# A change to a kernel

A Trainium2 kernel in raw Bass. Each change is traced through the code before it is run; then its result is given, and at the end why.

## The inputs

From the reference program:

~~~python
D_MODEL = 1024
BATCH = 1
SEQ = 256
DEPTH = 2
CTX_LEN = 256
GRID_W = 64
MLA_HEADS = 8
QK_NOPE_DIM = 64
QK_ROPE_DIM = 32
QK_HEAD_DIM = QK_NOPE_DIM + QK_ROPE_DIM
V_HEAD_DIM = 64
Q_LORA_RANK = 256
KV_LORA_RANK = 128
MLA_OUT = MLA_HEADS * V_HEAD_DIM
CONV_DIM = 512
CONV_K = 3
IN_SPLITS = [Q_LORA_RANK,
             Q_LORA_RANK + KV_LORA_RANK,
             Q_LORA_RANK + KV_LORA_RANK + QK_ROPE_DIM,
             Q_LORA_RANK + KV_LORA_RANK + QK_ROPE_DIM + CONV_DIM,
             Q_LORA_RANK + KV_LORA_RANK + QK_ROPE_DIM + 2 * CONV_DIM]
D_IN = Q_LORA_RANK + KV_LORA_RANK + QK_ROPE_DIM + 3 * CONV_DIM
KV_COL_START = Q_LORA_RANK
KV_COL_END = Q_LORA_RANK + KV_LORA_RANK + QK_ROPE_DIM
MIX_WIDTH = MLA_OUT + CONV_DIM
D_FF = 2816
N_MOD = 9
ROPE_BASE = 10000.0
EPS = 1e-6
Q_BLOCK = 128
ATTN_SCALE = 1.0 / math.sqrt(QK_HEAD_DIM)
HEAD_DIM = 64
ROPE_THETA = 10000.0
NEG_INF = -1e30
NA_HEADS = 8
NA_WIN_H = 8
NA_WIN_W = 16
DIFF_HEADS = 4
SWA_BLOCK = 128
def setup_inputs(seed=0):
    out = dict(first_inputs(seed))
    for name, value in second_inputs(seed + 1).items():
        if name != "x":
            out[name + "_2"] = value
    return out
def setup_inputs(seed=0):
    import zlib
    import numpy as np
    out = dict(_drawn_inputs(seed))
    spreads = {}
    factors = {'ctx': 3.274,
     'b_ada': 2.979,
     'q_norm_w': 8.0,
     'kv_norm_w': 8.0,
     'norm1_g_2': 5.319,
     'norm2_g_2': 4.097,
     'na_rpb_2': 8.0,
     'diff_lambda_2': 4.436,
     'diff_subln_g_2': 4.998,
     'swa_sink_2': 8.0}
    for name, (base, spread) in spreads.items():
        noise = np.random.default_rng([zlib.crc32(name.encode()), seed]).standard_normal(out[name].shape)
        drawn = base * np.exp(spread * noise) if base else spread * noise
        out[name] = __import__('jax').numpy.asarray(drawn.astype(out[name].dtype))
    for name, factor in factors.items():
        out[name] = (out[name] * factor).astype(out[name].dtype)
    return out
~~~

## The kernel

This version passes the check below. Parts that the changes do not touch are left out, as marked.

~~~python
from contextlib import ExitStack
from functools import lru_cache
import concourse.bass as bass
import numpy as np
from concourse import mybir
F32 = mybir.dt.float32
F32R = mybir.dt.float32r
U32 = mybir.dt.uint32
BF16 = mybir.dt.bfloat16
ALU = mybir.AluOpType
ACT = mybir.ActivationFunctionType
AX = mybir.AxisListType.X
P = 128
D = 1024
KC = D // P
TL, TC = 256, 256
T = TL + TC
LAT, CTX = slice(0, TL), slice(TL, T)
# ... lines 19 to 31 left out
MODS = 2 * (MOD1 + MOD2) * KC
# ... lines 33 to 42 left out
PH, NKEYS, TOPK = 8, 128, 16
# ... lines 44 to 49 left out
SLOTS = 8
UNIT = 2048
BANKS = 8
PAIRS = NKEYS // 2
# ... lines 54 to 58 left out
OUT_BANKS = 6
X_BANKS = ((0, 1), (6, 7))
WORK = 22016
def param_layout():
    sizes = dict(
# ... lines 64 to 66 left out
        ident=P, norm_w=2 * 3 * KC, b_ada=2 * MOD1 * KC, b_mod=2 * MOD2 * KC, cond1=KC * 2)
    at, out = 0, {}
# ... lines 69 to 72 left out
def streams():
# ... lines 74 to 76 left out
    peer = lambda l: [(f"peer_q_{l}", 8, UNIT), (f"peer_keys_{l}", 1, UNIT), (f"up_{l}", PAIRS, UNIT), (f"down_{l}", PAIRS, UNIT)]
# ... lines 78 to 80 left out
ORDER = {0: (3, 2, 0, 1), 1: (0, 1)}
# ... lines 82 to 88 left out
def routing_units(l):
    tile, between, blocks = (16, 2, DENSE[0] // BLOCK) if l == 0 else (28, 4, DENSE[1] // BLOCK)
    first = tile * len(ORDER[l])
# ... lines 92 to 97 left out
def routing_panels(l):
    tiles, gates, rest = routing_units(l)
    keys, picks, up, p = [0], {}, {}, 4
# ... lines 101 to 121 left out
def picked_unit(place):
    kind, k, c = place
# ... lines 124 to 144 left out
def row_before(q):
    before = [k for k in range(q) if row_buffer(k) == row_buffer(q)]
    return (before[-1] if before else None), len(before)
@lru_cache(maxsize=None)
def gathered_behind(q):
    before = row_before(q)[0]
# ... lines 151 to 166 left out
def pool_splits(l, gates, n):
    before = 0 if l == 0 else NKEYS - len(split_beside(0))
# ... lines 169 to 176 left out
class Plan:
    def __init__(self):
# ... lines 179 to 203 left out
        for l, name in ((0, "even"), (1, "odd")):
# ... lines 205 to 213 left out
            keys, picks, up, behind = routing_panels(l)
            tiles = routing_units(l)[0]
            for j in range(len(tiles)):
                self.key_unit[l, j] = self.use(name, f"peer_keys_{l}", 0, UNIT, 16 + keys[j] + 3)
                first = 0 if j == 0 else tiles[j - 1][keys_at(l, j - 1)] // 2
# ... lines 219 to 227 left out
    def ffn(self, name, n, l):
        self.panel0[name], self.in_unit[name], self.out_unit[name] = self.panels, [], []
        self.mod_unit[name] = [[] for _ in range(FC + KC)]
        def mods(slot):
# ... lines 232 to 250 left out
        self.eng, self.sem, self.n = eng, sem, 0
# ... lines 252 to 260 left out
    at, out = 0, []
    for first, last, width in PAIR_BLOCKS:
# ... lines 263 to 268 left out
def spread(ap, axis, n):
    ap = ap.unsqueeze(axis)
    return ap.to_broadcast([n if i == axis else s for i, s in enumerate(ap.shape)])
def build(nc, d, out_dram, stop=None):
    plan = Plan()
    lay, n_params = param_layout()
    with ExitStack() as ctx:
        sb = lambda name, shape: ctx.enter_context(nc.sbuf_tensor(name, shape, F32))
        sem = lambda name: ctx.enter_context(nc.semaphore(name))
# ... lines 278 to 280 left out
        def high_low(name, shape, at, floats=0):
            return nc.alloc_sbuf_tensor_at(name, shape, F32R, offset=at + 4 * floats)
        ring, ring_at = placed("weight_ring", [P, SLOTS, UNIT])
# ... lines 284 to 290 left out
        mods = sb("mods", [P, MODS, 2])
# ... lines 292 to 300 left out
        ps = [ctx.enter_context(nc.psum_tensor(f"bank{b}", [P, 512], F32)) for b in range(BANKS)]
# ... lines 302 to 322 left out
        ident, iota = param("ident"), param("iota")
# ... lines 324 to 327 left out
        square_sum, norm_scale, table_out = small[:, 56:60], small[:, 60:64], small[:, 15:16]
# ... lines 329 to 333 left out
        slot_full = [sem(f"slot_full{s}") for s in range(SLOTS)]
        panel_done = sem("panel_done")
# ... lines 336 to 341 left out
        rows_gathered = [sem(f"rows_gathered{b}") for b in range(2 * ROW_BUFFERS + 1 + LATE_BUFFERS)]
        picked_done, picked_gelu, picked_turned = sem("picked_done"), sem("picked_gelu"), sem("picked_turned")
        rows_summed = sem("rows_summed")
        squares_ready, root_ready, scaled_ready = sem("squares_ready"), sem("root_ready"), sem("scaled_ready")
# ... lines 346 to 351 stand in the diff
        values_half = sem("values_half")
        parts_rounded, parts_split = sem("parts_rounded"), sem("parts_split")
# ... lines 354 to 360 stand in the diff
        lora_ready, conv_input, conv_ready = sem("lora_ready"), sem("conv_input"), sem("conv_ready")
        scores_done, max_ready, exp_done = sem("scores_done"), sem("max_ready"), sem("exp_done")
        probs_turned, turned_copied = sem("probs_turned"), sem("turned_copied")
# ... lines 364 to 378 left out
        final_added, final_weighted, final_squared, final_bias = (sem(f"final_{n}") for n in ("added", "weighted", "squared", "bias"))
# ... lines 380 to 383 left out
        for l in range(2):
            m1 = lambda v, l=l: mod1[:, l, v * KC:(v + 1) * KC, :]
            last = TL if l == 1 else T
# ... lines 387 to 393 left out
        for l, name in ((0, "even"), (1, "odd")):
            m2 = lambda v, l=l: mod2[:, l, v * KC:(v + 1) * KC, :]
            last = TL if l == 1 else T
            stages.append(("norm", f"{name}_norm", dict(t=T, gain=gain2[:, l, 0], shift=m2(0))))
            stages.append((name, name, dict(t=last, gate=m2(2))))
            stages.append(("norm", f"peer_norm_{l}", dict(t=last, gain=gain2[:, l, 1], shift=m2(3))))
            stages.append(("peer", f"peer_{l}", dict(t=last, l=l, gate=m2(5))))
        if stop is not None:
            stages = stages[:stop]
        norm_of = {}
        for i, (kind, name, s) in enumerate(stages):
            if kind in ("norm", "final"):
                before = stages[i - 1][0]
                s["order"] = (2, 3, 4, 5, 7, 6, 0, 1) if name == "odd_norm" else tuple(range(KC))
# ... lines 408 to 419 stand in the diff
        h_high = high_low("h_high", [P, KC, T], work_at, high_at)
        in_high = high_low("in_high", [P, 2, UNIT], work_at, high_at + KC * T)
        assert high_at + KC * T + 2 * UNIT <= WORK
# ... lines 423 to 499 left out
        def parts_order(name):
            pairs, before = parts_of(name)
# ... lines 502 to 593 left out
        def unit_high(name, k):
            if k == 2:
                return third_high["even" if name == "even" else name[:3]][:, :]
            return high_of(name)[1][:, k % 2, :]
        def units_rounded(name, k):
            return at[name]["rounds"] - at[name]["normed"] // KC + max(k, 1) + 1
        def weight_unit(name, s, k):
            if name[:3] == "ffn":
                return plan.in_unit[name][k]
            first = dict(mix="in_{}", even="even_in", odd="odd_in", peer="peer_q_{}")[name.split("_")[0]]
            return plan.unit0[first.format(s.get("l"))] + k
        def squares_of(name, s, k):
            if s["before"] in ("mods", "final"):
                return h[:, k, :]
            if s["pooled"]:
                at_k = (0, T, gelu_at, gelu_at + T, gelu_at + 2 * T, T, gelu_at, gelu_at + T)[k]
                return work[:, at_k:at_k + T]
            if not s["joined"]:
                t = s.get("t", TL)
                return work[:, k % (2 * T // t) * t:k % (2 * T // t) * t + t]
            if k in (0, KC - 1):
                return h[:, KC - 1, :] if s["before"] == "ffn" else work[:, 0:T]
            return ps[4 + k % 2][:, :] if s["before"] == "ffn" else work[:, (1 + k % 2) * T:(2 + k % 2) * T]
# ... lines 617 to 680 left out
        for kind, name, s in stages:
# ... lines 682 to 687 left out
        at = {}
        for i, (kind, name, s) in enumerate(stages):
            at[name] = dict(counts)
            at[name]["stage"] = i
            if kind == "mods":
                counts["mod"] += len(s["rounds"])
            if kind in ("norm", "final"):
                counts["norm"] += 1
                counts["square"] += KC
# ... lines 697 to 702 stand in the diff
            if kind in ("ffn", "mix", "even", "odd", "peer"):
                counts["added"] += KC
                counts["rounds"] += dict(ffn=FC, mix=8, even=12, odd=6, peer=8)[kind]
            if kind == "ffn":
                counts["ffn"] += 1
            if kind == "mix":
                counts["square"] += 3
                counts["root"] += 2
# ... lines 711 to 722 left out
                counts["ptile"] += nt
                counts["rtile"] += DENSE[s["l"]] // P
# ... lines 725 to 733 left out
        def _(sp):
            first = lay["ident"][0]
            sp.dma_start(params[:, first:], d["params"][:, first:]).then_inc(params_loaded, 16)
            sp.dma_start(x[:, :, LAT], d["x"]).then_inc(x_loaded, 16)
            sp.dma_start(x[:, :, CTX], d["ctx"]).then_inc(x_loaded, 16)
            names = [name for _, name, _ in stages]
            last_panel = [last for *_, last in plan.loads]
            def load(u):
# ... lines 742 to 746 left out
                sp.dma_start(ring[:, u % SLOTS, 0:w], d[stream][index]).then_inc(slot_full[u % SLOTS], 16)
            def peer_loads(name, l, t):
                nt, b0, t0, p0 = t // P, at[name]["peer"], at[name]["ptile"], plan.panel0[name]
# ... lines 750 to 815 left out
            while u < len(plan.loads) and plan.loads[u][0] in names:
                name = plan.loads[u][0]
                if u == plan.in_unit["ffn1_0"][2]:
                    sp.dma_start(params[:, 0:first], d["params"][:, 0:first]).then_inc(tables_loaded, 16)
# ... lines 820 to 825 left out
                if u == plan.in_unit["ffn2_1"][0] and "final1" in names:
                    sp.wait_ge(normed, at["mix_1"]["normed"])
                    sp.dma_start(x[:, :, CTX], d["ctx_2"]).then_inc(ctx2_loaded, 16)
# ... lines 829 to 840 left out
        def barrier(eng, me, k, wait=True):
# ... lines 842 to 846 left out
        def _(pe):
            mm = nc.tensor.matmul
            def full(u):
                pe.wait_ge(slot_full[u % SLOTS], 16 * (u // SLOTS + 1))
            def block_of(u, j, width=P):
                return ring[:, u % SLOTS, j * width:(j + 1) * width]
            def panel(bank, u, j0, src, cols, n=KC):
                for kc in range(n):
                    i = mm(ps[bank][:, 0:cols], block_of(u, j0 + kc), src[:, kc, 0:cols], start=kc == 0, stop=kc == n - 1)
                i.then_inc(panel_done, 1)
            def first_products(name, s, blocks):
# ... lines 858 to 869 stand in the diff
                        for bank, k, j0, cols in blocks:
                            mm(ps[bank][:, 0:cols], w_high[:, k, w(j0 + kc - 1)], h_low[:, kc - 1, 0:cols], start=False, stop=False)
                for bank, k, j0, cols in blocks:
                    pe.wait_ge(in_split, r0 + k + 1)
                    slot = weight_unit(name, s, k) % SLOTS
                    for kc in range(KC):
                        i = mm(ps[bank][:, 0:cols], ring_low[:, slot, w(j0 + kc)], high[:, kc, 0:cols], start=False, stop=kc == KC - 1)
# ... lines 877 to 894 left out
            def mods_stage(name, s):
                norm = norm_of[name][1]
                pe.wait_ge(cond_ready, 1)
                pe.wait_ge(rows_copied, 1)
                for kc in range(KC):
                    if kc == FIRST_SUMS:
                        pe.wait_ge(squares_ready, KC)
# ... lines 902 to 904 left out
                        i.then_inc(summed, KC)
                    if kc == FIRST_SCALE:
                        scale_columns(0, norm)
                    mod_unit(plan.unit0["mods"] + kc, kc)
                for k in range(len(EARLY)):
                    turn_rows(name, k)
            def keep_busy(bank, n):
                for _ in range(n):
                    mm(ps[bank][:, 0:TL], ident, param("cos1"), start=True, stop=True)
            def scale_columns(k, s):
                pe.wait_ge(inverse_ready, k + 1)
# ... lines 916 to 921 stand in the diff
                    pe.wait_ge(squares_ready, q0 + k + 1)
                    i = mm(ps[bank][:, 0:cols], ones[:], src, start=k == 0, stop=k == len(srcs) - 1)
                i.then_inc(panel_done, 1)
            def sums(name, s, k):
                q, t = at[name]["square"] + k, s.get("t", TL)
                pe.wait_ge(squares_ready, q + 1)
                for tt in range(t // P):
                    i = mm(ps[s["sum_bank"]][:, tt:tt + 1], squares_of(name, s, k)[:, tt * P:tt * P + P], ones[:, 0:1],
                           start=k == 0 and tt == 0, stop=k == KC - 1, skip_group_check=True)
                i.then_inc(summed, 1)
            def sums_behind(name, k):
                if name in norm_of and 0 <= k < KC:
                    sums(*norm_of[name], k)
            def joined_sums(name):
                if name not in norm_of:
                    return
                name, s = norm_of[name]
# ... lines 939 to 953 stand in the diff
                for k in (KC - 2, 0, KC - 1):
                    if k:
                        pe.wait_ge(squares_ready, q + k + 1)
                    else:
                        pe.wait_ge(squares_pooled, POOLED)
                    for tt in range(T // P):
                        i = mm(ps[s["sum_bank"]][:, tt:tt + 1], squares_of(name, s, k)[:, tt * P:tt * P + P], ones[:, 0:1],
                               start=k == KC - 2 and tt == 0, stop=k == KC - 1, skip_group_check=True)
                    i.then_inc(summed, 1)
            def norm_stage(name, s):
                if s["before"] == "mods":
                    return
                if s["before"] == "final":
                    for k in range(KC):
                        sums(name, s, k)
                scale_columns(at[name]["norm"], s)
                keep_busy(s["sum_bank"], 3 if s.get("t", TL) == TL else 5)
            def ffn_stage(name, s):
                t, f0, o0, r0 = s["t"], at[name]["ffn"] * FC, at[name]["ffn"] * KC, at[name]["rounds"]
                def gate_up(u, f):
                    pe.wait_ge(pair_free, f0 + f + 3)
                    pe.wait_ge(in_split, r0 + f + 1)
                    for m in range(2):
                        for kc in range(KC):
                            w = slice((m * KC + kc) * P, (m * KC + kc + 1) * P)
                            o = split_product(ps[2 * (f % 2) + m][:, 0:t], unit_high(name, f)[:, w], ring_low[:, u % SLOTS, w],
# ... lines 980 to 986 left out
                for dc in range(KC):
                    if dc == 2:
                        pe.wait_ge(pair_free, f0 + FC + 4)
                    if dc >= 4:
                        pe.wait_ge(x_added, at[name]["added"] + dc - 3)
# ... lines 992 to 1003 left out
            def out_product(name, t):
# ... lines 1005 to 1020 left out
                for dc in range(KC):
                    if dc >= 2:
                        pe.wait_ge(proj_split, b0 + dc + 1)
                    if dc >= OUT_BANKS:
                        pe.wait_ge(x_added, at[name]["added"] + dc - OUT_BANKS + 1)
                    product(dc, range(KC - late, KC) if dc < 2 else range(KC)).then_inc(panel_done, 1)
                joined_sums(name)
            def attention(name, beside_first_scores=lambda: None):
                jobs, dsts, subs = job_lists[name]
                n, m0, ns = 2 * len(jobs), at[name]["tile"], len(subs)
                def scores(i):
# ... lines 1032 to 1034 left out
                    mm(ps[m % 4][:, 0:j["nk"]], j["q"][q], j["k"], start=True, stop=True).then_inc(scores_done, 1)
                def turn(i):
# ... lines 1037 to 1069 left out
                def turn_inverses(p):
                    pe.wait_ge(inverses_ready, 2 * (at[name]["out"] + p - ns) + 2)
                    for t in range(2):
                        inv = row_inv[:, inverses_of(name, p, t)]
                        for k in range(2):
                            o = mm(ps[6 + p % 2][HD * k:HD * k + HD, TL + t * P:TL + t * P + P], inv[:, k:k + 1].to_broadcast([P, HD]),
                                   ident, start=True, stop=True)
# ... lines 1077 to 1114 left out
            def h_projections(name, s, specs, p=0):
# ... lines 1116 to 1121 left out
                for k, j0, cols in specs:
                    pe.wait_ge(bank_free, f0 + p - 3)
                    pe.wait_ge(in_split, r0 + k + 1)
# ... lines 1125 to 1132 left out
            def value_rows(name, s, k0, width, p, tiles, half=None, bank0=None):
# ... lines 1134 to 1138 left out
                for k in range(k0, k0 + KC // per):
                    pe.wait_ge(in_split, r0 + k + 1)
# ... lines 1141 to 1203 left out
            def peer_stage(name, s):
                l, t, f0 = s["l"], s["t"], at[name]["free"]
                t0, r0 = at[name]["ptile"], at[name]["rtile"]
# ... lines 1207 to 1302 left out
                def last_pair():
# ... lines 1304 to 1316 left out
                    for i, dc in enumerate((2, 3, 4, 5, 7, 6, 0, 1)):
# ... lines 1318 to 1321 left out
                        nc.tensor.transpose(ps[dc][:, picked_tokens], picked_sum[:, dc, :], ident).then_inc(picked_turned, 1)
# ... lines 1323 to 1357 left out
        def _(act):
            A = nc.scalar.activation
            def round_unit(name, s, k):
                u = weight_unit(name, s, k)
                act.wait_ge(slot_full[u % SLOTS], 16 * (u // SLOTS + 1))
                if name == "even" and k == 10:
                    act.wait_ge(values_half, 1)
# ... lines 1365 to 1377 stand in the diff
                        act.wait_ge(summed, at[name]["summed"] + k - 2 * T // t + 1)
                    if s["joined"] and k == KC - 1:
# ... lines 1380 to 1385 stand in the diff
                    square(*norm_of[name], k)
            def load_roots(name):
                wait_for(act, table_ready, at[name]["norm"] - ("final1" in at and at[name]["stage"] > at["final1"]["stage"]))
                A(table_out, eps[:, 0:1], ACT.Sqrt).then_inc(table_ready, 1)
            def norm_stage(name, s):
                t, tiles = s.get("t", TL), slice(0, s.get("t", TL) // P)
                if s["before"] == "final":
                    for k in range(KC):
                        square(name, s, k)
                if s["before"] != "mods":
# ... lines 1396 to 1408 stand in the diff
                        i.then_inc(normed, 1)
                        act.wait_ge(normed, at[name]["normed"] + kc + 1)
                        A(high[:, kc, 0:t], h[:, kc, 0:t], ACT.Copy).then_inc(h_rounded, 1)
                    round_unit(*s["next"], 2)
            def ffn_stage(name, s):
                t, f0, p0 = s["t"], at[name]["ffn"] * FC, plan.panel0[name]
                o0, q0 = at[name]["ffn"] * KC, p0 + 2 * FC
                def round_out(v):
                    u = plan.out_unit[name][v]
                    act.wait_ge(slot_full[u % SLOTS], 16 * (u // SLOTS + 1))
# ... lines 1419 to 1423 left out
                    A(out_part(v), ring[:, u % SLOTS, 0:FH * P], ACT.Copy).then_inc(out_rounded, 1)
                def round_chunk(f):
# ... lines 1426 to 1431 left out
                    A(ffn_high(f)[:, 0:t], ffn_hidden[:, f, 0:t], ACT.Copy).then_inc(ffn_rounded, 1)
# ... lines 1433 to 1466 left out
            def round_part(name, kc):
                w = T if name in ("mix_0", "even") else TL
                A(parts_high[name][:, kc, 0:w], h[:, kc, 0:w], ACT.Copy).then_inc(parts_rounded, 1)
            def round_proj(name, dc):
                u = proj_unit(name, dc)
                act.wait_ge(slot_full[u % SLOTS], 16 * (u // SLOTS + 1))
                if dc >= proj_buffers(name):
                    act.wait_ge(panel_done, proj_panel(name) + dc - proj_buffers(name) + 1)
                A(proj_weights(name, dc), ring[:, u % SLOTS, dc % 2 * D:dc % 2 * D + D], ACT.Copy).then_inc(proj_rounded, 1)
# ... lines 1476 to 1484 left out
            def attention(name):
# ... lines 1486 to 1509 left out
                def copy_inverses(p):
# ... lines 1511 to 1513 left out
                    A(rows_of(name)[:, p % 2].rearrange("p a b -> p (a b)"), ps[6 + p % 2][:, TL:2 * TL], ACT.Copy).then_inc(inverses_copied, 1)
                def copy_sub(q):
                    r = turns_before_sub(name, q)
                    act.wait_ge(probs_turned, r + 1)
                    A(subs[q], ps[4 + r % 2][:, 0:2 * P], ACT.Copy, scale=sub_gain).then_inc(turned_copied, 1)
# ... lines 1519 to 1524 left out
                pairs, before = parts_of(name)
# ... lines 1526 to 1561 left out
            def mix_stage(name, s):
# ... lines 1563 to 1565 left out
                for c, (src, cols, p) in enumerate(((mla_cq[:, 0], t, 0), (mla_cq[:, 1], t, 1), (mla_ckv, T, 2))):
                    act.wait_ge(bank_free, f0 + p + 1)
                    A(mla_sq[:, c, 0:cols], src[:, 0:cols], ACT.Square).then_inc(squares_ready, 1)
# ... lines 1569 to 1616 left out
            def peer_stage(name, s):
# ... lines 1618 to 1620 left out
                keys, picked, up, behind = routing_panels(l)
# ... lines 1622 to 1639 left out
                def copy_gates(q):
# ... lines 1641 to 1643 left out
                    for c in range(2 * (q % 2), 2 * (q % 2) + 2):
                        act.wait_ge(gates_done, 4 * (g0 + b) + c + 1)
                        A(gate_tile[:, b % 2, :, 4 * c:4 * c + 4], ps[KEY_BANK + c][:, :].rearrange("p (t k) -> p k t", k=P),
                          ACT.Copy).then_inc(gates_copied, 1)
# ... lines 1648 to 1663 left out
                for j, units in enumerate(tiles):
# ... lines 1665 to 1678 left out
                    A(routed[:, :, tt * P:tt * P + P], ps[TURN_BANK][:, 0:3 * P].rearrange("p (a b) -> p a b", b=P),
                      ACT.Copy).then_inc(routed_copied, 1)
# ... lines 1681 to 1695 left out
                def round_pair(m):
                    u = ud + m
                    act.wait_ge(slot_full[u % SLOTS], 16 * (u // SLOTS + 1))
                    if m >= 2:
                        act.wait_ge(panel_done, q0 + m - 1)
                    for k in (1, 0):
                        A(down_high[:, m % 2, k, :], ring[:, u % SLOTS, k * D:k * D + D], ACT.Copy).then_inc(down_rounded, 1)
                def round_hidden(m, k):
                    act.wait_ge(hidden_made, e0 + 2 * m + k + 1)
                    A(hidden_parts(l, m, k)[0], gelu_in(l, m, k), ACT.Copy).then_inc(hidden_rounded, 1)
# ... lines 1706 to 1712 left out
                for m in range(1, PAIRS):
# ... lines 1714 to 1720 left out
                    if l == 1 and m == 10:
                        act.wait_ge(gate_spread, 1)
                        for k in range(2):
                            A(gate_row[:, half_cols(k)], ps[k][:, :], ACT.Copy).then_inc(gate_copied, 1)
# ... lines 1725 to 1732 left out
            def mods_stage(name, s):
# ... lines 1734 to 1736 left out
                A(h[:, :, :], x[:, :, :], ACT.Square).then_inc(squares_made, 1)
                act.wait_ge(summed, KC)
# ... lines 1739 to 1746 left out
        def _(dve):
# ... lines 1748 to 1751 left out
            def take_rounds(name, rounds, first=0):
                for k, r in enumerate(rounds, first):
# ... lines 1754 to 1757 left out
                    V.tensor_tensor(tiles(mods[:, chunks, :]),
                                    ps[5 + m % 2][:, :].rearrange("p (c j r) -> p j c r", j=TILES, r=32)[:, :, :, 0:2],
                                    tiles(spread(bias_all[:, chunks], 2, 2)), ALU.add).then_inc(mods_ready, 1)
            def mods_stage(name, s):
# ... lines 1762 to 1765 left out
                V.tensor_tensor(h[:, 0, :], h[:, 0, :], h[:, 1, :], ALU.add).then_inc(squares_ready, KC)
                dve.wait_ge(root_ready, 1)
                V.reciprocal(norm_scale, square_sum).then_inc(inverse_ready, 1)
                dve.wait_ge(panel_done, p0 + FIRST_SCALE + 1)
                r = ps[norm_of[name][1]["scale_bank"]][:, 0:T]
                for kc in range(KC):
                    V.tensor_tensor(h[:, kc, :], x[:, kc, :], r, ALU.mult).then_inc(scaled_ready, 1)
# ... lines 1773 to 1779 left out
            def mod_sums(name, slot):
                for u in plan.mod_unit[name][slot]:
                    chunk = PER_ROUND * len(EARLY) + 2 * (plan.mod_read[u] - 1)
                    dve.wait_ge(slot_full[u % SLOTS], 16 * (u // SLOTS + 1))
                    dve.wait_ge(cond_ready, 2 if chunk < 2 * MOD1 * KC else 3)
                    for c in range(2):
                        w = ring[:, u % SLOTS, c * D:c * D + D]
                        wait_for(dve, products_made, 2 * (plan.mod_read[u] - 1) + c)
                        V.scalar_tensor_tensor(mod_product, w, 1.0, cond_rows[:, 0, :], ALU.mult, ALU.mult,
                                               accum_out=mods[:, chunk + c, 0:1]).then_inc(products_made, 1)
# ... lines 1790 to 1795 left out
            def half_gate(l, n):
                gate = mod1[:, l, (3 * n + 2) * KC:(3 * n + 3) * KC, :]
# ... lines 1798 to 1818 left out
            def attention_params():
                dve.wait_ge(lam_exps, 1)
                link(V.tensor_tensor(lam_tmp[:, 4:5], lam_tmp[:, 3:4], lam_tmp[:, 2:3], ALU.subtract))
                steps.count(V.tensor_scalar(neg_lam, lam_tmp[:, 4:5], -LAM_INIT, None, ALU.add))
                steps.count(V.tensor_scalar(sub_gain, param("subln"), 1.0 - LAM_INIT, None, ALU.mult))
# ... lines 1824 to 1838 stand in the diff
            def split_chunk(name, kc, t):
                dve.wait_ge(h_rounded, at[name]["normed"] - KC + kc + 1)
                V.tensor_tensor(h_low[:, kc, 0:t], h[:, kc, 0:t], high_of(name)[0][:, kc, 0:t].bitcast(F32), ALU.subtract)\
                    .then_inc(h_split, 1)
            def norm_stage(name, s):
                t, tiles = s.get("t", TL), s.get("t", TL) // P
# ... lines 1845 to 1858 stand in the diff
                        if kc >= 2:
                            split_chunk(s["next"][0], kc - 2, t)
                        if kc == 5:
                            split_unit(*s["next"], 1)
                    split_chunk(s["next"][0], KC - 2, t)
                    split_chunk(s["next"][0], KC - 1, t)
                    split_unit(*s["next"], 2)
                else:
# ... lines 1867 to 1878 stand in the diff
                    t, total = s.get("t", TL), squares_of(name, s, 0)
                    dve.wait_ge(squares_ready, at[name]["square"] + k + 1)
                    wait_for(dve, squares_added, at[name]["joined"] + k - 1)
                    V.tensor_tensor(total[:, 0:t], total[:, 0:t], squares_of(name, s, k)[:, 0:t], ALU.add).then_inc(squares_added, 1)
            def ffn_stage(name, s):
# ... lines 1884 to 1916 left out
                for dc in range(KC):
                    if dc + 1 < KC:
                        split_out(2 * dc + 2)
                    if name == "ffn2_1" and dc == 0:
                        add_biases(len(plan.mod_read), trunk, MODS)
# ... lines 1922 to 1928 stand in the diff
                    if name == "ffn1_0" and dc == KC - 2:
                        add_biases(sum(BESIDE[name]), MOD1 * KC - 2 * BESIDE[name][1], MOD1 * KC)
                        norm_gains(0, [], [2])
# ... lines 1932 to 1934 left out
            def split_part(name, kc):
                w = T if name in ("mix_0", "even") else TL
                dve.wait_ge(parts_rounded, at[name]["parts"] + parts_order(name).index(kc) + 1)
                V.tensor_tensor(h_low[:, kc, 0:w], h[:, kc, 0:w], parts_high[name][:, kc, 0:w].bitcast(F32), ALU.subtract)\
                    .then_inc(parts_split, 1)
            def split_proj(name, dc):
                slot, w = proj_unit(name, dc) % SLOTS, slice(dc % 2 * D, dc % 2 * D + D)
                dve.wait_ge(proj_rounded, at[name]["parts"] + dc + 1)
                V.tensor_tensor(ring_low[:, slot, w], ring[:, slot, w], proj_weights(name, dc).bitcast(F32), ALU.subtract)\
                    .then_inc(proj_split, 1)
            def add_outs(name, gate, t):
# ... lines 1946 to 1952 stand in the diff
                jobs, dsts, subs = job_lists[name]
                n, m0, ns = 2 * len(jobs), at[name]["tile"], len(subs)
                def maximum(i):
# ... lines 1956 to 1972 left out
                def join_probs(i):
                    m, nk = m0 + i, jobs[step_at(i)[0]]["nk"]
                    k, first, second = m % 8, probs[:, (m - 1) % 4, 0:nk], probs[:, m % 4, 0:nk]
# ... lines 1976 to 1979 left out
                    V.scalar_tensor_tensor(first, second, factor, first, ALU.mult, ALU.add).then_inc(probs_joined, 1)
# ... lines 1981 to 2000 left out
                pairs, before = parts_of(name)
# ... lines 2002 to 2046 left out
            def mix_stage(name, s):
# ... lines 2048 to 2058 left out
                V.tensor_tensor(mla_kpe[pe_rows, LAT], a[pe_rows], b[pe_rows], ALU.add).then_inc(bank_free, 1)
# ... lines 2060 to 2087 left out
                for c in range(2):
                    p = 18 + c
                    arrived(name, p)
                    if t == T:
                        dve.wait_ge(context_copied, at[name]["context"] + c + 1)
# ... lines 2093 to 2106 left out
            def rotated_chunks(name, s, p, dst, chunks, ctx_too, scale=1.0):
                last = 9 if name == "even" else 5
                for c in range(chunks):
# ... lines 2110 to 2113 left out
                    V.tensor_tensor(dst[:, c, LAT], a, b, ALU.add).then_inc(bank_free, 1)
# ... lines 2115 to 2184 left out
            def peer_stage(name, s):
# ... lines 2186 to 2194 left out
                b0, e0, r0 = at[name]["peer"], at[name]["peer"] * NKEYS, at[name]["rtile"]
# ... lines 2196 to 2296 left out
                def marks(q):
# ... lines 2298 to 2301 left out
                    first = first_mark[:, q % 2]
# ... lines 2303 to 2385 left out
        def _(pool):
# ... lines 2387 to 2409 left out
            def peer_stage(name, s):
                l, b0 = s["l"], at[name]["peer"]
                e0 = b0 * NKEYS
                def gather(q):
                    before, n = row_before(q)
# ... lines 2415 to 2445 left out
                if l == 0:
                    after, norm = norm_of[name]
# ... lines 2448 to 2543 left out
    both = [np.stack([a["c" + suffix][0], a["c_ctx" + suffix]]) for suffix in ("", "_2")]
# ... lines 2545 to 2552 left out
    dc = np.arange(GRID)[None, None, :] - col[:, None, None] + GRID - 1
# ... lines 2554 to 2570 left out
    for name, (at, size) in lay.items():
# ... lines 2572 to 2585 left out
~~~

## The check

Each version is built for the chip and then run in the instruction-level simulator with its race detector on. The run must end, and the outputs must be finite and agree with the reference within bounds. A version can fail by a data race, a semaphore race, a deadlock, NaN or inf, wrong values, a read of memory that it has not written, or a refusal by the build. The simulator fills memory that was never written with NaN and refuses most reads of bytes that still belong to an earlier tile.

## Change 1, to the kernel above

~~~diff
--- before.py
+++ after.py
@@ -346,6 +346,7 @@
         x_added, summed, inverse_ready, table_ready = sem("x_added"), sem("summed"), sem("inverse_ready"), sem("table_ready")
         normed = sem("normed")
         h_rounded, h_split = sem("h_rounded"), sem("h_split")
+        half_added, half_squared, half_spread, half_scaled = (sem(f"half_{n}") for n in ("added", "squared", "spread", "scaled"))
         up_rounded, up_split, up_split_dve = sem("up_rounded"), sem("up_split"), sem("up_split_dve")
         down_rounded, down_split, down_split_dve = sem("down_rounded"), sem("down_split"), sem("down_split_dve")
         hidden_made, hidden_rounded, hidden_ready = sem("hidden_made"), sem("hidden_rounded"), sem("hidden_ready")
@@ -354,7 +355,8 @@
         proj_rounded, proj_split = sem("proj_rounded"), sem("proj_split")
         ffn_rounded, ffn_split = sem("ffn_rounded"), sem("ffn_split")
         out_rounded, out_split, out_half = sem("out_rounded"), sem("out_split"), sem("out_half")
-        in_rounded, in_split, second_rounded = sem("in_rounded"), sem("in_split"), sem("second_rounded")
+        in_rounded, in_split = sem("in_rounded"), sem("in_split")
+        first_rounded, second_rounded = sem("first_rounded"), sem("second_rounded")
         silu_ready, pair_free = sem("silu_ready"), sem("pair_free")
         bank_free, keys_copied = sem("bank_free"), sem("keys_copied")
         context_copied, values_copied = sem("context_copied"), sem("values_copied")
@@ -408,12 +410,14 @@
                 s["sum_bank"], s["scale_bank"] = (7, 4) if name == "final2" else (2, 5) if before == "peer" else (5, 4) if before == "final" else (7, 6)
                 s["before"], s["joined"] = before, before in ("ffn", "mix", "even", "odd")
                 s["pooled"] = name == "odd_norm"
+                s["halves"] = kind == "norm" and s["t"] == T and before != "mods"
+                s["halved"] = s["halves"] and s["joined"]
                 s["sums"] = 2 if s["joined"] else 3 if s["pooled"] else KC
                 if kind == "norm":
                     s["next"] = stages[i + 1][1:]
                 norm_of[stages[i - 1][1]] = name, s
         counts = dict(norm=0, added=0, ffn=0, free=4, square=0, root=0, lora=0, conv=0, tile=0, out=0, mod=0,
-                      peer=0, ptile=0, rtile=0, parts=0, scaled=0, normed=0, rounds=0, keys=0, context=0, pv=0, summed=0, joined=0, turn=0)
+                      peer=0, ptile=0, rtile=0, parts=0, scaled=0, normed=0, rounds=0, keys=0, context=0, pv=0, summed=0, joined=0, turn=0, halves=0, halved=0)
         take = scratch()
         ffn_hidden, ffn_silu, mod_rows = take(FC, T), take(2, T), take(2, COLS)
         high_at = (FC + 2) * T + 2 * COLS
@@ -697,6 +701,8 @@
                 counts["summed"] += s["sums"]
                 counts["joined"] += (KC - 2) * s["joined"]
                 counts["root"] += 1
+                counts["halves"] += s["halves"]
+                counts["halved"] += s["halved"]
                 counts["scaled"] += KC
             if kind == "norm":
                 counts["normed"] += KC
@@ -858,12 +864,14 @@
                 r0, n0 = at[name]["rounds"], at[name]["normed"] - KC
                 high, w_high = high_of(name)
                 w = lambda j: slice(j * P, j * P + P)
-                pe.wait_ge(in_rounded, units_rounded(name, 0))
-                pe.wait_ge(second_rounded, at[name]["normed"] // KC)
+                pe.wait_ge(first_rounded, at[name]["normed"] // KC)
                 for kc in range(KC + 1):
                     if kc < KC:
                         pe.wait_ge(h_rounded, n0 + kc + 1)
                         for bank, k, j0, cols in blocks:
+                            if kc == 0 and k:
+                                pe.wait_ge(second_rounded, at[name]["normed"] // KC)
+                                pe.wait_ge(in_rounded, units_rounded(name, 1))
                             mm(ps[bank][:, 0:cols], w_high[:, k, w(j0 + kc)], high[:, kc, 0:cols], start=kc == 0, stop=False)
                     if kc:
                         pe.wait_ge(h_split, n0 + kc)
@@ -916,6 +924,8 @@
                 for tt in range(s.get("t", TL) // P):
                     i = mm(ps[s["scale_bank"]][:, tt * P:tt * P + P], norm_scale[:, tt:tt + 1].to_broadcast([P, P]), ident,
                            start=True, stop=True)
+                    if s["halves"] and tt == 1:
+                        i.then_inc(half_spread, 1)
                 i.then_inc(panel_done, 1)
             def sum_squares(bank, srcs, cols, q0):
                 for k, src in enumerate(srcs):
@@ -939,15 +949,20 @@
                 q, t = at[name]["square"], s.get("t", TL)
                 for last in (False, True):
                     if last:
-                        keep_busy(s["scale_bank"], t // TL)
-                        pe.wait_ge(squares_ready, q + KC)
+                        keep_busy(s["scale_bank"], 1)
+                        if not s["halved"]:
+                            pe.wait_ge(squares_ready, q + KC)
                     else:
                         pe.wait_ge(squares_added, at[name]["joined"] + KC - 2)
                     for tt in range(t // P):
+                        if last and s["halved"] and tt == 0:
+                            pe.wait_ge(half_squared, at[name]["halved"] + 1)
+                        if last and s["halved"] and tt == 2:
+                            pe.wait_ge(squares_ready, q + KC)
                         i = mm(ps[s["sum_bank"]][:, tt:tt + 1], squares_of(name, s, 0)[:, tt * P:tt * P + P], ones[:, 0:1],
                                start=not last and tt == 0, stop=last, skip_group_check=True)
                     i.then_inc(summed, 1)
-                keep_busy(s["scale_bank"], 2)
+                keep_busy(s["scale_bank"], 1)
             def pooled_sums(name):
                 name, s = norm_of[name]
                 q = at[name]["square"]
@@ -1365,13 +1380,18 @@
                 elif k > 2:
                     act.wait_ge(panel_done, plan.loads[weight_unit(name, s, k - 2 if k != 4 else 1)][4])
                 A(unit_high(name, k), ring[:, u % SLOTS, :], ACT.Copy).then_inc(in_rounded, 1)
+            def round_half(name, s):
+                u = weight_unit(name, s, 1)
+                act.wait_ge(slot_full[u % SLOTS], 16 * (u // SLOTS + 1))
+                A(unit_high(name, 1)[:, D:], ring[:, u % SLOTS, D:], ACT.Copy).then_inc(in_rounded, 1)
             def square(name, s, k):
                 t, kc = s.get("t", TL), s["order"][k]
                 if s["before"] == "final":
                     act.wait_ge(scaled_ready, at[name]["scaled"] - KC + k + 1)
                     act.wait_ge(ctx2_loaded, 16)
                 else:
-                    act.wait_ge(x_added, at[name]["added"] - KC + k + 1)
+                    if not (s["halved"] and k == KC - 1):
+                        act.wait_ge(x_added, at[name]["added"] - KC + k + 1)
                     if s["pooled"] and k >= POOLED:
                         act.wait_ge(squares_pooled, k - POOLED + 1)
                     elif not s["joined"] and not s["pooled"] and k >= 2 * T // t:
@@ -1380,6 +1400,12 @@
                         act.wait_ge(summed, at[name]["summed"] + 1)
                     elif s["joined"] and k >= 3:
                         act.wait_ge(squares_added, at[name]["joined"] + k - 2)
+                if s["halved"] and k == KC - 1:
+                    act.wait_ge(half_added, at[name]["halved"] + 1)
+                    A(squares_of(name, s, k)[:, LAT], x[:, kc, LAT], ACT.Square).then_inc(half_squared, 1)
+                    act.wait_ge(x_added, at[name]["added"])
+                    A(squares_of(name, s, k)[:, CTX], x[:, kc, CTX], ACT.Square).then_inc(squares_ready, 1)
+                    return
                 A(squares_of(name, s, k)[:, 0:t], x[:, kc, 0:t], ACT.Square).then_inc(squares_ready, 1)
             def square_behind(name, k):
                 if name in norm_of and 0 <= k < KC:
@@ -1396,13 +1422,19 @@
                     act.wait_ge(summed, at[name]["summed"] + s["sums"])
                     A(square_sum[:, tiles], ps[s["sum_bank"]][:, tiles], ACT.Sqrt, bias=eps[:, 0:1], scale=1.0 / D).then_inc(root_ready, 1)
                 if "next" in s:
-                    round_unit(*s["next"], 0)
+                    round_half(*s["next"])
                     if s["before"] == "mods":
                         act.wait_ge(gains_ready, 1)
                     high = high_of(s["next"][0])[0]
                     for kc in range(KC):
-                        act.wait_ge(scaled_ready, at[name]["scaled"] + kc + 1)
+                        if not (s["halves"] and kc == 0):
+                            act.wait_ge(scaled_ready, at[name]["scaled"] + kc + 1)
                         for half in range(t // TL):
+                            if s["halves"] and kc == 0:
+                                if half == 0:
+                                    act.wait_ge(half_scaled, at[name]["halves"] + 1)
+                                else:
+                                    act.wait_ge(scaled_ready, at[name]["scaled"] + 1)
                             c = slice(half * TL, half * TL + TL)
                             i = A(h[:, kc, c], h[:, kc, c], ACT.Identity, bias=s["shift"][:, kc, half:half + 1],
                                   scale=s["gain"][:, kc, half:half + 1])
@@ -1824,15 +1856,21 @@
                 b = param("bias", h=NA_H * 6, c=GRID)
                 dve.wait_ge(bias_loaded, 16)
                 steps.count(V.tensor_tensor(b, b, spread(param("near"), 1, NA_H * 6), ALU.add))
+            def round_first(name, s):
+                u = weight_unit(name, s, 0)
+                dve.wait_ge(slot_full[u % SLOTS], 16 * (u // SLOTS + 1))
+                V.tensor_copy(unit_high(name, 0), ring[:, u % SLOTS, :]).then_inc(first_rounded, 1)
             def round_second(name, s):
                 u = weight_unit(name, s, 1)
                 dve.wait_ge(slot_full[u % SLOTS], 16 * (u // SLOTS + 1))
-                V.tensor_copy(unit_high(name, 1), ring[:, u % SLOTS, :]).then_inc(second_rounded, 1)
+                V.tensor_copy(unit_high(name, 1)[:, 0:D], ring[:, u % SLOTS, 0:D]).then_inc(second_rounded, 1)
             def split_unit(name, s, k):
                 u = weight_unit(name, s, k)
-                if k == 1:
-                    dve.wait_ge(second_rounded, at[name]["normed"] // KC)
+                if k == 0:
+                    dve.wait_ge(first_rounded, at[name]["normed"] // KC)
                 else:
+                    if k == 1:
+                        dve.wait_ge(second_rounded, at[name]["normed"] // KC)
                     dve.wait_ge(in_rounded, units_rounded(name, k))
                 V.tensor_tensor(ring_low[:, u % SLOTS, :], ring[:, u % SLOTS, :], unit_high(name, k).bitcast(F32), ALU.subtract)\
                     .then_inc(in_split, 1)
@@ -1845,14 +1883,22 @@
                 r = ps[s["scale_bank"]][:, 0:t]
                 first = s["before"] == "mods"
                 if "next" in s:
-                    round_second(*s["next"])
+                    round_first(*s["next"])
                 if not first:
                     dve.wait_ge(root_ready, at[name]["root"] + 1)
                     V.reciprocal(norm_scale[:, 0:tiles], square_sum[:, 0:tiles]).then_inc(inverse_ready, 1)
+                if "next" in s:
+                    round_second(*s["next"])
+                if s["halves"]:
+                    dve.wait_ge(half_spread, at[name]["halves"] + 1)
+                    V.tensor_tensor(h[:, 0, LAT], x[:, 0, LAT], r[:, LAT], ALU.mult).then_inc(half_scaled, 1)
+                if not first:
                     dve.wait_ge(panel_done, plan.panel0[name] + 1)
                 if "shift" in s:
                     for kc in range(KC):
-                        if not first:
+                        if s["halves"] and kc == 0:
+                            V.tensor_tensor(h[:, 0, CTX], x[:, 0, CTX], r[:, CTX], ALU.mult).then_inc(scaled_ready, 1)
+                        elif not first:
                             V.tensor_tensor(h[:, kc, 0:t], x[:, kc, 0:t], r, ALU.mult).then_inc(scaled_ready, 1)
                         if kc == 1:
                             split_unit(*s["next"], 0)
@@ -1867,12 +1913,16 @@
                     for kc in s["order"]:
                         V.scalar_tensor_tensor(x[:, kc, 0:t], x[:, kc, 0:t], s["gain"][:, kc:kc + 1], r,
                                                ALU.mult, ALU.mult).then_inc(scaled_ready, 1)
-            def add_to_x(src_bank, gate, kc, t):
+            def add_to_x(src_bank, gate, kc, t, first=None):
                 for half in range(t // TL):
                     c = slice(half * TL, half * TL + TL)
                     i = V.scalar_tensor_tensor(x[:, kc, c], ps[src_bank][:, c], gate[:, kc, half:half + 1], x[:, kc, c],
                                                ALU.mult, ALU.add)
+                    if first is not None and half == 0:
+                        i.then_inc(first, 1)
                 return i
+            def half_of_last(name, dc):
+                return half_added if dc == KC - 1 and name in norm_of and norm_of[name][1]["halved"] else None
             def join_squares(name, k):
                 if name in norm_of and 1 <= k < KC - 1:
                     name, s = norm_of[name]
@@ -1922,7 +1972,7 @@
                         second_gains()
                     join_squares(name, dc - 1)
                     dve.wait_ge(panel_done, p0 + 2 * FC + dc + 1)
-                    add_to_x(dc % 4, s["gate"], dc, t).then_inc(x_added, 1)
+                    add_to_x(dc % 4, s["gate"], dc, t, half_of_last(name, dc)).then_inc(x_added, 1)
                     if dc + 1 < KC:
                         split_out(2 * dc + 3)
                     mod_sums(name, FC + dc)
@@ -1946,7 +1996,7 @@
                 for dc in range(KC):
                     join_squares(name, dc - 1)
                     dve.wait_ge(panel_done, proj_panel(name) + dc + 1)
-                    add_to_x(dc % OUT_BANKS, gate, dc, t).then_inc(x_added, 1)
+                    add_to_x(dc % OUT_BANKS, gate, dc, t, half_of_last(name, dc)).then_inc(x_added, 1)
                     if dc + proj_buffers(name) < KC:
                         split_proj(name, dc + proj_buffers(name))
             def attention(name, beside_first_scores=lambda: None):
~~~

### Trace

1. The hunks, in order.
 - New semaphores `half_added`, `half_squared`, `half_spread`, `half_scaled`, and `first_rounded`.
 - New flags `s["halves"]` (a norm, t == T = 512, not after mods) and `s["halved"]` (also joined), with counters for both.
 - `first_products` waits for unit 0 by `first_rounded`, and for unit 1 by `second_rounded` and `in_rounded`.
 - `scale_columns` signals `half_spread` at tt == 1, in `ps[s["scale_bank"]]`.
 - `joined_sums` takes its last pass in two waits; `keep_busy` counts shrink.
 - ACT: `round_half` replaces `round_unit(..., 0)`; the last `square` is cut into LAT and CTX; the first shift and gain is cut by halves.
 - DVE: `round_first` is added, `round_second` covers columns 0:D and moves, `split_unit` waits change, chunk 0 is scaled in two halves.
 - `add_to_x` may increment `half_added`.

2. Is the `in_rounded` count still right? Before, each norm gave it units 0 and 2; now it gives the upper half of unit 1, then unit 2. With n = `normed // KC`, earlier increments number r0 - n + 1. `units_rounded(name, 1)` is r0 - n + 2, the `round_half` increment, and k == 2 gives r0 - n + 3. The totals agree. `first_rounded` rises once per norm and is waited for at n. Closed.

3. Are all bytes of units 0 and 1 written before PE or DVE reads them? `round_first` writes all 2048 columns of unit 0. `round_second` writes 0:1024 and `round_half` writes 1024:2048. In `first_products`, the k == 1 product at kc == 0 waits for `second_rounded` and `in_rounded`; k == 0 needs only `first_rounded`. `split_unit` for k == 1 waits for both, so ACT has read the ring slot before `ring_low` overwrites it. Later chunks follow on PE's queue. Closed.

4. Could `round_first` overwrite bytes still in use? It now precedes the `root_ready` wait. After an ffn or an attention stage, the last `add_to_x` on DVE waited for that stage's last `panel_done`, and the Trainium skill (TensorE page) states that matmuls complete in program order, so PE's reads by then are done. After the peer stage the layout lines are left out and nothing is concluded.

5. Last square, joined case: ACT first waits for `summed` + 1. PE's first pass has then read the total, whose buffer `squares_of(name, s, 7)` shares. Then `half_added` at halved + 1, Square of LAT with `half_squared`; then `x_added` at its full count and Square of CTX with `squares_ready`. DVE may write x CTX while ACT reads x LAT: disjoint columns in SBUF. PE reads tt 0 and 1 after `half_squared`, tt 2 and 3 after `squares_ready` q + 8. No stale read.

6. Is there a cycle? PE's first pass needs `squares_added` for k = 1..6. `join_squares(name, dc - 1)` reaches k = 6 at dc = 7, before the add of chunk 7. ACT's last square needs that pass and then the chunk 7 add, which does not need the square. `at[name]["halved"]` is taken before the counter rises, so + 1 fits at the first, a middle and the last such norm. No cycle. A halved norm has t == 512, and layer 0 and the early layer 1 stages have matching widths, so half 0 and the returned instruction are distinct.

7. Chunk 0 on ACT: half 0 waits for `half_scaled`, half 1 for `scaled_ready`. DVE writes h CTX while ACT rewrites h LAT in place: disjoint. For `even_norm`, whose squares lie in h, DVE's write of h[:, 0, LAT] follows `half_spread`, which follows the sums. Closed.

8. The early scale itself. PE runs, for tt = 0..3, `ps[s["scale_bank"]][:, tt * P:tt * P + P]`, 128 fp32 columns each. All four lie in one bank of 512 columns, on all four quadrants. At tt == 1 comes `i.then_inc(half_spread, 1)`. DVE runs `dve.wait_ge(half_spread, ...)` and then `V.tensor_tensor(h[:, 0, LAT], x[:, 0, LAT], r[:, LAT], ALU.mult)`, where `r = ps[s["scale_bank"]][:, 0:t]`. Question: is PE out of that bank by then?

9. For a joined norm the bank is 6. At the signal, matmuls tt = 0 and 1 are complete, columns 0:256. PE has no wait before tt = 2 and 3, which write columns 256:512 of bank 6. DVE reads columns 0:256 of bank 6 with nothing ordering it after tt = 3; `panel_done` is waited for only after that multiply. The bytes are disjoint, so no value is torn at byte level.

10. The Trainium skill (PSUM page) says that a TensorE write and a VectorE read of the same bank and quadrant at the same time collide even on disjoint columns, with an error raised and wrong data read. The old code waited for `panel_done` at tt = 3 before any read. The added semaphore removes exactly that ordering. The same holds after "final" (bank 4) and "peer" (bank 5).

11. Does anything else space them out? Between the signal and DVE's read only the semaphore's latency stands, while two fp32 matmuls of 128 columns follow at once on PE. If `round_second` is still running on DVE when the signal comes, the read may start later, but that is timing, not order. After tt = 3, `keep_busy` uses the sum bank, a different one.

12. Weighing: counts, halves and reuse close on the printed lines. The fault that stands is the unordered PE write and DVE read in one PSUM bank at every norm with `halves`. Whether it is met rests on the check treating bank sharing as a conflict, which its list of failures names under data races; a byte-level view alone would let the version through. The forecast is a data race in the scale bank.

Verdict before the run: it fails with a data race (chance of passing: 42 in 100).

### Result

The version failed with a data race.

~~~text
PsumBankConflict: PSUM bank conflict (core 0): DVE READ(bank6) and the earlier PE WRITE(bank6) both use PSUM bank 6, partitions 0-31, and nothing orders them: the earlier instruction is PE instruction #1642 and engine DVE is only synchronized with PE instructions through #1640.
Prior Instruction I-3930 :  PE Matmult out=[dt.float32@bank6_set+384:[[512, 128], [1, 128]]] in=[dt.float32@params_set+4903:[[5335, 128], [1, 128]], dt.float32@small_set+63:[[64, 128], [0, 128]]] start_tensor_calc=True stop_tensor_calc=True tile_size=(128, 128) tile_position=(0, 0)  update:S[panel_done]++1
Current Instruction I-34271 : DVE TensorTensor wait:S[half_spread]>=1 out=[dt.float32@h_set:[[4096, 128], [1, 256]]] in=[dt.float32@x_set:[[4096, 128], [1, 256]], dt.float32@bank6_set:[[512, 128], [1, 256]]] op=AluOpType.mult  update:S[half_scaled]++1
~~~

## Trying a fix

Steps 8 to 10 already found this fault. In the message, PE #1642 is tt = 3 (column 384 of bank 6, `panel_done`), while `half_spread` brings DVE only through #1640, tt = 1. A repair that keeps DVE's early read must put the early half in a bank that PE leaves alone until DVE has read it.

~~~diff
--- before.py
+++ after.py
@@ -922,9 +922,12 @@
             def scale_columns(k, s):
                 pe.wait_ge(inverse_ready, k + 1)
+                if s["halves"]:
+                    for tt in range(TL // P):
+                        i = mm(ps[s["sum_bank"]][:, tt * P:tt * P + P], norm_scale[:, tt:tt + 1].to_broadcast([P, P]), ident,
+                               start=True, stop=True)
+                    i.then_inc(half_spread, 1)
                 for tt in range(s.get("t", TL) // P):
                     i = mm(ps[s["scale_bank"]][:, tt * P:tt * P + P], norm_scale[:, tt:tt + 1].to_broadcast([P, P]), ident,
                            start=True, stop=True)
-                    if s["halves"] and tt == 1:
-                        i.then_inc(half_spread, 1)
                 i.then_inc(panel_done, 1)
             def sum_squares(bank, srcs, cols, q0):
@@ -983,4 +986,6 @@
                         sums(name, s, k)
                 scale_columns(at[name]["norm"], s)
+                if s["halves"]:
+                    pe.wait_ge(half_scaled, at[name]["halves"] + 1)
                 keep_busy(s["sum_bank"], 3 if s.get("t", TL) == TL else 5)
             def ffn_stage(name, s):
@@ -1892,5 +1897,5 @@
                 if s["halves"]:
                     dve.wait_ge(half_spread, at[name]["halves"] + 1)
-                    V.tensor_tensor(h[:, 0, LAT], x[:, 0, LAT], r[:, LAT], ALU.mult).then_inc(half_scaled, 1)
+                    V.tensor_tensor(h[:, 0, LAT], x[:, 0, LAT], ps[s["sum_bank"]][:, LAT], ALU.mult).then_inc(half_scaled, 1)
                 if not first:
                     dve.wait_ge(panel_done, plan.panel0[name] + 1)
~~~

The sum bank is free once `inverse_ready` arrives, since ACT has taken its roots, and `keep_busy` already relied on that. PE fills it first, then writes only the scale bank, and waits for `half_scaled` before touching the sum bank again. DVE needs only `half_spread` for that multiply, so no cycle forms. The remaining risk is a hidden fault, most likely in the early `round_first` after a peer stage, where layout lines are left out. Chance of passing: 77 in 100.

The patched version passed the check.

The run confirms the cure: the early half now lies in the sum bank, and `half_scaled` orders `keep_busy` after DVE's read; the version was not run on a chip. The overlap of DVE's first multiply with the four writes to the scale bank stays. Given up are two extra matmuls at each norm with `halves`, and `keep_busy` there starting without waiting for DVE. The forecast's risk in `round_first`, likely only, since it rested on left-out lines, did not show.

## Why change 1 failed

The deciding rule is the bank rule, stated by the message and by the Trainium skill (PSUM page): two engines on one bank and quadrant conflict even on disjoint columns. Before the change, DVE's wait for `panel_done` protected these lines.

A run on the chip would be harmed when the two accesses overlap: the same page gives `PSUM_COLLISION`, status 1004 and mostly wrong data for colliding reads (not run).

The trace in hindsight. The forecast was right. Steps 8 to 10 decided it, and they hold. One clause of step 12 lacks support: the printed list of failures says only "a data race" and does not name bank sharing. Step 12 left open whether the check objects to bank sharing on disjoint bytes; the message settles that it does. The peer and final cases of step 10 (banks 5 and 4) rest on the code's bank table, while the message reports the joined case alone. Step 6's claim of matching stage widths rests partly on left-out lines, and step 4 rightly concluded nothing for the peer layout. Step 11's note that `keep_busy` used a different bank from DVE's read held there; the patched version makes that sum bank a read bank, hence its new wait.

To carry over. When a semaphore is moved earlier so that a reader can start on the first part of a PSUM bank, check whether the writing engine still has later writes to the same bank and quadrant that nothing orders after the read; disjoint columns do not separate them.
